# A change to a kernel

A Trainium2 kernel in raw Bass. Each change is traced through the code before it is run; then its result is given, and at the end why.

## The inputs

From the reference program:

~~~python
D_MODEL = 1024
BATCH = 1
SEQ = 256
DEPTH = 2
N_A = DEPTH // 2
N_B = DEPTH - N_A
POOL_WINDOWS = (2, 4, 8, 16)
POOL_GROUP = D_MODEL // len(POOL_WINDOWS)
N_HEADS = 16
HEAD_DIM = 64
N_KV_GROUPS = 4
HEADS_PER_GROUP = N_HEADS // N_KV_GROUPS
CMP_STRIDE = 16
CMP_LEN = 2 * CMP_STRIDE
CMP_HIDDEN = 128
SLC_BLOCK = 64
N_SELECT = 16
WINDOW = 512
Q_BLOCK = 64
N_BRANCH = 3
ROPE_THETA = 500000.0
ROT_DIM = HEAD_DIM // 4
D_FF = 2816
CONV_W = 3
PLE_DIM = 256
EPS = 1e-6
NEG = -1e30
FORCE_SCORE = 1e4
GRID_W = 64
CTX_LEN = 256
N_MOD = 6
SSD_HEADS = 16
SSD_HEAD_DIM = 64
SSD_INNER = SSD_HEADS * SSD_HEAD_DIM
SSD_GROUPS = 4
SSD_STATE = 128
SSD_CONV = 5
SSD_CHUNK = 128
SSD_BC = SSD_GROUPS * SSD_STATE
SSD_CONV_DIM = SSD_INNER + 2 * SSD_BC
SSD_STATE_COLS = SSD_CONV_DIM + 2 * SSD_HEADS
CF_CH = 1024
CF_KERNEL = 31
AB_IN = SSD_INNER + SSD_STATE_COLS + 2 * CF_CH
AB_OUT = SSD_INNER + CF_CH
HG_HEADS = 8
HG_DK = 128
HG_DV = D_MODEL // HG_HEADS
HG_KEY = HG_HEADS * HG_DK
def setup_inputs(seed=0):
    out = dict(first_inputs(seed))
    for name, value in second_inputs(seed + 1).items():
        if name != "x":
            out[name + "_2"] = value
    return out
def setup_inputs(seed=0):
    import zlib
    import numpy as np
    out = dict(_drawn_inputs(seed))
    spreads = {}
    factors = {'cmp_pos_k': 4.206,
     'cf_dw_b_2': 3.074,
     'cf_ln_b_2': 3.688,
     'hg_lb_2': 19.452,
     'norm_kv': 2.987,
     'ssd_conv_b_2': 3.086}
    for name, (base, spread) in spreads.items():
        noise = np.random.default_rng([zlib.crc32(name.encode()), seed]).standard_normal(out[name].shape)
        drawn = base * np.exp(spread * noise) if base else spread * noise
        out[name] = jnp.asarray(drawn.astype(out[name].dtype))
    for name, factor in factors.items():
        out[name] = (out[name] * factor).astype(out[name].dtype)
    return out
~~~

## The kernel

This version passes the check below. Parts that the changes do not touch are left out, as marked.

~~~python
from collections import namedtuple
from contextlib import ExitStack, contextmanager
import numpy as np
import concourse.bass as bass
from concourse import mybir
F32 = mybir.dt.float32
F32R = mybir.dt.float32r
BF16 = mybir.dt.bfloat16
I32 = mybir.dt.int32
U32 = mybir.dt.uint32
ALU = mybir.AluOpType
ACT = mybir.ActivationFunctionType
AX = mybir.AxisListType
P = 128
D = 1024
KD = D // P
T = 256
# ... lines 18 to 22 left out
WINDOWS = (2, 4, 8, 16)
MAXWIN = max(WINDOWS)
# ... lines 25 to 28 left out
CMP_STRIDE, CMP_LEN = 16, 32
# ... lines 30 to 34 left out
def stage_semaphores(k, stage, *names):
    sems = [k.nc.alloc_semaphore(f"{stage}_{n}") for n in names]
    k.clear_finished()
    yield sems
    k.finished = sems
class Kit:
# ... lines 41 to 49 left out
    def sb(self, name, shape, dtype=F32):
        return self.ctx.enter_context(self.nc.sbuf_tensor(name, shape, dtype))
# ... lines 52 to 64 left out
        def one(s, i):
            n = first + s
            at = n % RING
            sp.wait_ge(used, i * (RING // per * mult) + base + (s // per + 1) * mult)
            sp.dma_start(self.ring[:, at], self.weights[n + RING + i * RING]).then_inc(self.landed[at], 16)
        if rounds > 1:
            with sp.Fori(0, rounds) as i:
                for s in range(RING):
                    one(s, i)
        else:
            rounds = 0
        for s in range(rounds * RING, count):
            one(s, 0)
    def slot(self, pe, n, i=0):
        at = n % RING
        pe.wait_ge(self.landed[at], 16 * (n // RING + 1) + i * 16)
        return self.ring[:, at]
NORM_SEMS = ("squared", "summed", "rooted", "normed")
NORM_BANK = 7
def norm_scalar(k, act, sems, x, n):
    squared, summed, rooted, _ = sems
    for t in range(KD):
        act.activation(k.sq[:, t, 0:n], x[:, t, :], ACT.Square).then_inc(squared, 1)
    act.wait_ge(summed, 1)
    act.activation(k.root[:, 0:n], k.ps[:, NORM_BANK, 0:n], ACT.Sqrt, scale=1.0 / D, bias=k.eps[:, 0:1]).then_inc(rooted, 1)
def norm_tensor(k, pe, sems, n):
    squared, summed, _, _ = sems
    for t in range(KD):
# ... lines 93 to 104 stand in the diff
    k.ones = k.sb("ones", [P, P])
    k.ident = k.sb("ident", [P, P])
    k.eps = k.sb("eps", [P, 1])
    k.sq = k.sb("sq", [P, KD, T2])
    k.root = k.sb("root", [P, T2])
    k.rstd = k.sb("rstd", [P, T2])
    k.h = k.sb("h", [P, KD, T2])
def constants(k, loads):
    nc = k.nc
    with stage_semaphores(k, "constants", "cleared") as (cleared,), nc.Block(name="constants") as block:
        @block.sync
        def _(sp):
            for (to, of), landed in zip(loads, (k.x_landed, k.gains_landed)):
                sp.dma_start(to, of).then_inc(landed, 16)
        @block.gpsimd
        def _(pool):
            pool.memset(k.ones[:, :], 1.0)
            pool.memset(k.eps[:, :], EPS)
            pool.memset(k.ident[:, :], 0.0).then_inc(cleared, 1)
            pool.wait_ge(cleared, 1)
            pool.affine_select(out=k.ident[:, :], in_=k.ident[:, :], compare_op=ALU.not_equal, fill=1.0,
                               base=0, pattern=[[-1, P]], channel_multiplier=1)
def pool_mixer(k, x, gain, scale, rcount_in, rest):
    nc = k.nc
    first = k.take(2)
    with ExitStack() as local:
        hp = local.enter_context(nc.sbuf_tensor("pool_h", [P, KD, MAXWIN + T], F32))
        wa = local.enter_context(nc.sbuf_tensor("pool_wa", [P, KD, MAXWIN + T], F32))
# ... lines 133 to 152 stand in the diff
                k.prefill(sp)
                for to, of in rest:
                    sp.dma_start(to, of).then_inc(rest_loaded, 16)
                k.refill(sp, first, 2, mixed, mult=4)
                sp.wait_ge(rest_loaded, 16 * len(rest))
            @block.scalar
            def _(act):
                act.activation(k.root[:, 0:1], k.ones[:, 0:1], ACT.Square)
                act.wait_ge(k.x_landed, 16)
                norm_scalar(k, act, norm, x, T)
            @block.vector
            def _(dve):
                for b in (hp, wa, wb):
# ... lines 166 to 172 stand in the diff
                    tiles = slice(first, last)
                    dve.tensor_tensor(padded(dst, tiles), padded(src, tiles), shifted(src, tiles, WINDOWS[gi] // 2), ALU.add)
# ... lines 175 to 209 stand in the diff
                            mm = pe.matmul(k.ps[:, mt, 0:T], w[:, 4 * gg + 2 * m + c, :],
                                           u[:, gi * gt + c, :], start=(c == 0), stop=(c == 1))
                        mm.then_inc(mixed, 1)
def product_of_parts(pe, out, w, x, start, stop):
    (w_hi, w_lo), (x_hi, x_lo) = w, x
    pe.matmul(out, w_hi, x_hi, start=start, stop=False)
    pe.matmul(out, w_hi, x_lo, start=False, stop=False)
    return pe.matmul(out, w_lo, x_hi, start=False, stop=stop)
def conv_ffn(k, x, gain, taps, name):
    nc = k.nc
    DOWN_PAIRS = KF // 2
    UNITS = 2 * (KF + DOWN_PAIRS)
    first = k.take(UNITS)
    YB = 2
    WB = 4
    BANKS = 4
    PLAIN = 3
    AHEAD = 6
    with ExitStack() as local:
        def sb(nm, shape, dtype=F32):
            return local.enter_context(nc.sbuf_tensor(f"{name}_{nm}", shape, dtype))
        h_hi = sb("h_hi", [P, KD, T], F32R)
        h_lo = sb("h_lo", [P, KD, T], F32R)
        hid = sb("hid", [P, 2, KF, T], F32R)
        x_hi, x_lo = hid[:, 0, KF - KD:, :], hid[:, 1, KF - KD:, :]
        y = k.h[:, 0:2 * YB, T:T2].rearrange("p (b h) t -> p b h t", h=2)
        v = k.h[:, 2 * YB:4 * YB, T:T2].rearrange("p (b h) t -> p b h t", h=2)
        w_hi = sb("w_hi", [P, WB, TILES, P], F32R)
        w_lo = sb("w_lo", [P, WB, TILES, P], F32R)
        with stage_semaphores(k, name, *NORM_SEMS, "x_rounded", "x_split", "rounded", "h_split", "used", "w_rounded", "w_split",
                              "scaled", "based", "conved", "gated", "made", "hid_rounded", "hidden", "summed_down") as sems, \
                nc.Block(name=name, no_gpsimd_drain=True) as block:
            norm, (x_rounded, x_split, rounded, h_split, used, w_rounded, w_split, scaled, based, conved, gated, made, hid_rounded,
                   hidden, down_done) = sems[:4], sems[4:]
# ... lines 244 to 248 left out
            def _(sp):
                k.refill(sp, first, UNITS, w_split)
            @block.tensor
            def _(pe):
# ... lines 253 to 269 left out
                norm_tensor(k, pe, norm, T)
# ... lines 271 to 287 left out
            def _(act):
# ... lines 289 to 293 left out
                def round_x(t):
                    act.mul(x_hi[:, t, :], x[:, t, :], gain[:, t:t + 1]).then_inc(x_rounded, 1)
# ... lines 296 to 300 left out
                for t in range(KD):
                    act.activation(k.sq[:, t, 0:T], x[:, t, :], ACT.Square).then_inc(norm[0], 1)
                for u in range(2, 5):
                    split(u)
                act.wait_ge(norm[1], 1)
                act.activation(k.root[:, 0:T], k.ps[:, NORM_BANK, 0:T], ACT.Sqrt, scale=1.0 / D, bias=k.eps[:, 0:1]).then_inc(norm[2], 1)
                split(5)
                for t in range(KD):
                    act.wait_ge(norm[3], t + 1)
# ... lines 310 to 332 left out
            def _(dve):
                def split(u):
                    if u < UNITS:
                        dve.wait_ge(w_rounded, u + 1)
                        dve.tensor_tensor(w_lo[:, u % WB], k.ring[:, (first + u) % RING], w_hi[:, u % WB], ALU.subtract
                                          ).then_inc(w_split, 1)
                def split_x(t):
                    dve.wait_ge(x_rounded, t + 1)
                    dve.scalar_tensor_tensor(x_lo[:, t, :], x[:, t, :], gain[:, t:t + 1], x_hi[:, t, :], ALU.mult, ALU.subtract
                                             ).then_inc(x_split, 1)
                def norm_x(t):
                    dve.scalar_tensor_tensor(k.h[:, t, 0:T], x[:, t, :], gain[:, t:t + 1], k.rstd[:, 0:T], ALU.mult, ALU.mult
                                             ).then_inc(norm[3], 1)
                def split_h(t):
                    dve.wait_ge(rounded, t + 1)
                    dve.tensor_tensor(h_lo[:, t, :], k.h[:, t, 0:T], h_hi[:, t, :], ALU.subtract).then_inc(h_split, 1)
# ... lines 349 to 354 left out
                dve.wait_ge(norm[2], 1)
# ... lines 356 to 364 left out
                def scale(p):
                    dve.wait_ge(used, 2 * p + 2)
                    dve.tensor_tensor(v[:, p % YB, :, :], k.ps[:, p % BANKS, :].rearrange("p (h t) -> p h t", h=2),
                                      k.rstd[:, 0:T].unsqueeze(1).broadcast_to([P, 2, T]), ALU.mult).then_inc(scaled, 1)
                    dve.drain()
                scale(0)
                for p in range(KF):
# ... lines 372 to 391 left out
                    dve.tensor_tensor(hid[:, 1, p], y[:, p % YB, 0], hid[:, 0, p], ALU.subtract).then_inc(hidden, 1)
# ... lines 393 to 398 left out
def ple(k, x, gain, p_in, name, context=None, scale=None):
# ... lines 400 to 403 left out
    order = [gate_slots + 1, gate_slots + 2, proj_slots, proj_slots + 1] + [gate_slots + m for m in range(3, KD)]
    own, other = slice(T, T2), slice(0, T)
    BEFORE = KD // 2 if context is not None else 1
    with ExitStack() as local:
        def sb(nm, shape, dtype=F32):
            return local.enter_context(nc.sbuf_tensor(f"{name}_{nm}", shape, dtype))
# ... lines 410 to 415 left out
        with stage_semaphores(k, name, "loaded", "p_rounded", "p_split", "x_scaled", "x_rounded", "x_split", "squared", "summed",
                              "rooted", "w_rounded", "w_split", "product", "used", "scaled", "gated", "added",
                              "next_squared", "next_summed", "next_rooted", "cleared", "c_squared", "c_summed", "c_rooted") as sems, \
                nc.Block(name=name, no_gpsimd_drain=True) as block:
            (loaded, p_rounded, p_split, x_scaled, x_rounded, x_split, squared, summed, rooted, w_rounded, w_split, product, used,
             scaled, gated, added, next_squared, next_summed, next_rooted, cleared, c_squared, c_summed, c_rooted) = sems
            @block.sync
            def _(sp):
                sp.dma_start(pt[:, :, :], p_in).then_inc(loaded, 16)
                k.refill(sp, gate_slots, 1, product)
                k.refill(sp, gate_slots + 1, 2, w_split)
                k.refill(sp, proj_slots, 2, w_split, base=2)
                k.refill(sp, gate_slots + 3, KD - 3, w_split, base=4)
            @block.tensor
            def _(pe):
                def parts(i, at):
                    return w_hi[:, i % WB, at, :], w_lo[:, i % WB, at, :]
                def gates(m):
                    i = order.index(gate_slots + m)
# ... lines 435 to 443 left out
                def project(h):
                    i = order.index(proj_slots + h)
# ... lines 446 to 452 left out
                def next_sums(tiles):
                    for t in tiles:
# ... lines 455 to 485 left out
            def _(act):
                def cast(i):
                    if i >= WB:
                        act.wait_ge(used, i - WB + 1)
                    act.copy(w_hi[:, i % WB], k.slot(act, order[i])).then_inc(w_rounded, 1)
# ... lines 491 to 503 left out
                for t in range(KD):
                    act.mul(x_hi[:, t, :], x[:, t, :], gain[:, t:t + 1]).then_inc(x_rounded, 1)
# ... lines 506 to 514 left out
                act.wait_ge(loaded, 16)
# ... lines 516 to 530 left out
                for m in range(3, KD):
                    if m + 4 < len(order):
# ... lines 533 to 548 left out
            def _(dve):
                def split(i):
                    dve.wait_ge(w_rounded, i + 1)
                    dve.tensor_tensor(w_lo[:, i % WB], k.ring[:, order[i] % RING], w_hi[:, i % WB], ALU.subtract).then_inc(w_split, 1)
                def apply_root(m):
                    if m:
                        dve.wait_ge(used, order.index(gate_slots + m) + 1)
# ... lines 556 to 564 left out
                for t in range(KD):
                    dve.tensor_scalar(k.h[:, t, own], x[:, t, :], gain[:, t:t + 1], None, ALU.mult).then_inc(x_scaled, 1)
# ... lines 567 to 569 left out
                for t in range(KD):
                    dve.wait_ge(x_rounded, t + 1)
                    dve.tensor_tensor(x_lo[:, t, :], k.h[:, t, own], x_hi[:, t, :], ALU.subtract).then_inc(x_split, 1)
# ... lines 573 to 578 left out
                dve.tensor_tensor(pt_lo[:, :, :], pt[:, :, :], pt_hi[:, :, :], ALU.subtract).then_inc(p_split, 1)
# ... lines 580 to 592 left out
                for m in range(3, KD):
                    if m + 4 < len(order):
# ... lines 595 to 601 left out
def nsa(k, x, gain_kv, gain_q, pos, rope, gate_w_in, cmp_w1_in, cmp_small_in, masks_in, modulated):
# ... lines 603 to 609 left out
    with local:
        def sb(name, shape, dtype=F32):
            return local.enter_context(nc.sbuf_tensor(name, shape, dtype))
        qn = sb("qn", [P, PAIRS, T])
        attn = qn
        with ExitStack() as tmp:
            def tb(name, shape, dtype=F32):
                return tmp.enter_context(nc.sbuf_tensor(name, shape, dtype))
# ... lines 618 to 651 left out
            with stage_semaphores(k, "nsa", "normed", "loaded", "w1_loaded", "cleared", "q_normed", "used", "angled", "sined",
# ... lines 653 to 655 left out
                                  "weighted", "turned", "c_turned", "pt_kept", "ptc_kept", "mixed", "out_kept") as sems, \
                    nc.Block(name="nsa", no_gpsimd_drain=True) as block:
                (normed, loaded, w1_loaded, cleared, q_normed, used, angled, sined,
# ... lines 659 to 661 left out
                       weighted, turned, c_turned, pt_kept, ptc_kept, mixed, out_kept) = sems
# ... lines 663 to 678 left out
                def _(sp):
                    for to, of in ((posf[:, :], pos), (small[:, :], cmp_small_in), (masks[:, :], masks_in),
                                   (gate_w[:, :, :], gate_w_in)):
                        sp.dma_start(to, of).then_inc(loaded, 16)
                    sp.dma_start(w1[:, :, :, :], cmp_w1_in).then_inc(w1_loaded, 16)
                    k.refill(sp, first, NK + NV + PAIRS, used)
                @block.gpsimd
                def _(pool):
                    pool.memset(vc[:, :, :], 0.0)
                    pool.memset(sc[:, :, :, :], 0.0)
                    pool.tensor_copy(ident_b[:, :], k.ident[:, :])
                    pool.wait_ge(loaded, 16 * LOADS)
                    pool.tensor_copy(mask_b[:, :], masks[:, 0:P])
                    pool.tensor_copy(cmask_b[:, :, :].rearrange("p q c -> p (q c)"), masks[:, P:P + 2 * NCMP])
                    pool.drain()
                    pool.sem_inc(cleared, 1)
                @block.tensor
                def _(pe):
# ... lines 697 to 744 left out
                    def weigh_branches():
                        pe.wait_ge(q_normed, KD)
                        pe.wait_ge(kc_roped, 1)
                        pe.wait_ge(loaded, 16 * LOADS)
# ... lines 749 to 783 left out
                    def scores(m):
# ... lines 785 to 791 left out
                        def rows(half):
                            return slice(half * HD, (half + 1) * HD)
# ... lines 794 to 800 left out
                        for qt, at, nk in ((0, S0, P), (1, S1, T)):
# ... lines 802 to 805 left out
                            for half in range(2):
                                to = k.ps[:, at + half, 0:2 * nk].rearrange("p (b t) -> p b t", b=2)[:, :, qt * P:(qt + 1) * P]
                                mm = pe.matmul(to, ident_b[:, :], mask_b[:, :].unsqueeze(1).broadcast_to([P, 2, P]),
# ... lines 809 to 838 left out
                    def mix(m):
# ... lines 840 to 853 left out
                        mm.then_inc(mixed, 1)
                    each_round(scores, project, turn_in, cross, mix, turn_rest)
                @block.scalar
                def _(act):
# ... lines 858 to 906 left out
                    def keep_turned(m):
                        act.wait_ge(turned, 3 * m + 1)
                        if m >= 2:
                            act.wait_ge(mixed, m - 1)
# ... lines 911 to 921 left out
                def _(dve):
# ... lines 923 to 933 left out
                    dve.wait_ge(loaded, 16 * LOADS)
# ... lines 935 to 938 left out
                    for part, quarter in ((0, 0.25), (1, 0.0)):
# ... lines 940 to 944 left out
                        dve.tensor_scalar(turns, turns, magic, None, ALU.subtract)
# ... lines 946 to 955 left out
                    def shift_blocks(m):
                        a, j = m // 2, m % 2
                        dve.wait_ge(used, m + 1)
                        for half in range(2):
                            rows = slice(half * HD, (half + 1) * HD)
                            for c0 in range(2):
                                ad = dve.tensor_tensor(
# ... lines 963 to 965 left out
                                    pos_emb[rows, a, c0, :].unsqueeze(1).broadcast_to([HD, NCMP, CMP_STRIDE]), ALU.add)
# ... lines 967 to 985 left out
                    ends = [cs[:, i, :].rearrange("p (c s) -> p c s", s=CMP_STRIDE)[:, 1:, CMP_STRIDE - 1]
                            .unsqueeze(1).broadcast_to([P, 2, NCMP]) for i in range(2)]
                    spin(kc[:, :, :], kc_raw[:, :, :], k.ps[:, CROSS, 0:2 * NCMP].rearrange("p (j c) -> p j c", j=2),
                         ends[0], ends[1], (kc_spun[:, 0], kc_spun[:, 1])).then_inc(kc_roped, 1)
                    def squeezed(at):
                        return sc[:, at].rearrange("p q (h c) -> p h q c", c=32)[:, :, :, 0:NCMP]
                    def tops(m):
# ... lines 993 to 1000 left out
                        dve.tensor_tensor(squeezed(m % 2), own, ctop[:, :, :].unsqueeze(3).broadcast_to([P, 2, QT, NCMP]), ALU.add
# ... lines 1002 to 1011 left out
                    def weigh(m):
# ... lines 1013 to 1017 left out
                        for qt in range(QT):
                            dve.tensor_tensor(own[:, :, qt, :], own[:, :, qt, :], ok[:, qt, :].unsqueeze(1).broadcast_to([P, 2, NCMP]),
# ... lines 1020 to 1038 left out
                        dve.tensor_tensor(own, own, total[:, :, :, 0].rearrange("p q h -> p h q").unsqueeze(3)
                                          .broadcast_to([P, 2, QT, NCMP]), ALU.mult).then_inc(weighted, 1)
                    def keep_out(m):
                        dve.wait_ge(mixed, m + 1)
# ... lines 1043 to 1052 left out
        linear_residual(k, "attn_out", o_slots, attn, T, x, slice(0, T), modulated)
def linear_residual(k, name, first, inp, n, x, x_cols, modulated):
# ... lines 1055 to 1057 left out
    with ExitStack() as local:
        def sb(nm, shape, dtype=F32):
            return local.enter_context(nc.sbuf_tensor(f"{name}_{nm}", shape, dtype))
        padded, rows = sb("cond", [P, KD, MOD_CG]), sb("rows", [P, MOD_RUN])
        in_hi, in_lo = sb("in_hi", [P, TILES, n], F32R), sb("in_lo", [P, TILES, n], F32R)
        w_hi, w_lo = sb("w_hi", [P, WB, TILES, P], F32R), sb("w_lo", [P, WB, TILES, P], F32R)
        with stage_semaphores(k, name, "product", "added", "mod_ready", "mod_used", "mod_taken", "mod_turned",
                              "w_rounded", "w_split", "in_rounded", "in_split") as sems, \
                nc.Block(name=name, no_gpsimd_drain=True) as block:
            (product, added, mod_ready, mod_used, mod_taken, mod_turned, w_rounded, w_split, in_rounded, in_split) = sems
            PER = 1 + MOD_PER
            @block.sync
            def _(sp):
                for m in range(KD):
                    for i in range(PER):
                        at = first + m * PER + i
                        if i < 2:
                            sp.wait_ge(mod_used if i else product, m + 1)
                        sp.dma_start(k.ring[:, at % RING], k.weights[at + RING]).then_inc(k.landed[at % RING], 16)
            @block.scalar
            def _(act):
                def round_w(m):
                    if m > WB:
                        act.wait_ge(product, m - WB + 1)
                    act.copy(w_hi[:, m % WB], k.slot(act, first + m * PER)).then_inc(w_rounded, 1)
                round_w(1)
                for t in range(0, TILES, 2):
                    act.copy(in_hi[:, t:t + 2, :], inp[:, t:t + 2, :]).then_inc(in_rounded, 1)
                act.activation(padded[:, :, 0:2], cond, ACT.Silu).then_inc(mod_ready, 1)
                for m in range(2, KD):
                    round_w(m)
                act.wait_ge(mod_used, KD)
                act.copy(rows[:, :], k.ps[:, MOD_BANK, :]).then_inc(mod_taken, 1)
            @block.tensor
            def _(pe):
                def mod_part(m):
                    def parts(i):
                        return k.slot(pe, first + m * PER + 1 + i)[:, :, :].rearrange("p a f -> p (a f)")
                    mod_product(k, pe, padded, parts, MOD_BANK, m).then_inc(mod_used, 1)
# ... lines 1097 to 1120 left out
            def _(dve):
                def split_w(m):
                    dve.wait_ge(w_rounded, m)
                    dve.tensor_tensor(w_lo[:, m % WB], k.ring[:, (first + m * PER) % RING], w_hi[:, m % WB], ALU.subtract
                                      ).then_inc(w_split, 1)
                def add(m):
                    dve.wait_ge(product, m + 1)
                    dve.tensor_tensor(x[:, m, x_cols], k.ps[:, m % BANKS, 0:n], x[:, m, x_cols], ALU.add).then_inc(added, 1)
                dve.memset(padded[:, :, 2:], 0.0).then_inc(mod_ready, 1)
                split_w(1)
                for t in range(0, TILES, 2):
                    dve.wait_ge(in_rounded, t // 2 + 1)
                    dve.tensor_tensor(in_lo[:, t:t + 2, :], inp[:, t:t + 2, :], in_hi[:, t:t + 2, :], ALU.subtract).then_inc(in_split, 1)
                add(0)
                for m in range(1, KD):
                    if m + 1 < KD:
                        split_w(m + 1)
                    if m == KD - 1:
                        dve.wait_ge(mod_turned, 1)
                        mod_keep(k, dve, 0, TURN_BANK, bias, mods, weights, gains)
                    add(m)
# ... lines 1142 to 1173 left out
def first_block_arrays(a):
# ... lines 1175 to 1191 left out
    d["pos_in"] = np.broadcast_to(a["positions"][0].astype(np.int32), (P, T))
# ... lines 1193 to 1199 left out
def first_block_shape_constants():
    d = {}
    t = np.arange(T)
    rc = np.stack([1.0 / np.minimum(t + 1, w) for w in WINDOWS]).astype(np.float32)
    d["rcount_in"] = np.broadcast_to(rc, (P, 4, T))
# ... lines 1205 to 1229 left out
XBC = (SH * SP_ + 2 * SG * SN) // P
# ... lines 1231 to 1242 left out
def final_scale_store(k, x, gain, out):
    nc = k.nc
    PER = 2
    with stage_semaphores(k, "final", "normed", "stored") as (normed, stored), nc.Block(name="final") as block:
        @block.vector
        def _(dve):
            for t in range(KD):
                dve.scalar_tensor_tensor(x[:, t, :], x[:, t, :], gain[:, t:t + 1], k.rstd[:, 0:T], ALU.mult, ALU.mult).then_inc(normed, 1)
        @block.sync
        def _(sp):
            for t in range(0, KD, PER):
                sp.wait_ge(normed, t + PER)
                sp.dma_start(out[:, t:t + PER, :], x[:, t:t + PER, :]).then_inc(stored, 16)
            sp.wait_ge(stored, 16 * (KD // PER))
MOD_CG, MOD_RUN = 32, 512
MOD_PER = P // MOD_CG * MOD_RUN // D
MOD_BANKS = N_MOD * D * MOD_CG // (MOD_RUN * P)
MOD_LATE = 2 * MOD_BANKS - 1
def mod_groups_in(step):
    return 2 if step < 4 else 1 if step < 36 else 0
def mod_product(k, pe, padded, w, bank, t):
    for j in range(P // MOD_CG):
# ... lines 1265 to 1267 left out
        mm = pe.matmul(k.ps[j * MOD_CG:(j + 1) * MOD_CG, bank, :], padded[:, t, :], of[:, at % D:at % D + MOD_RUN],
# ... lines 1269 to 1274 left out
def mod_keep(k, dve, n, bank, bias, mods, weights, gains):
    layer, third = divmod(n, MOD_BANKS)
    for q in range(MOD_RUN // P):
        tiles = slice(third * 16 + q, (third + 1) * 16, 4)
        of = k.ps[:, bank, q * P:(q + 1) * P].rearrange("p (j r) -> p j r", r=MOD_CG)[:, :, 0:2]
        b = bias[:, layer * N_MOD * KD:(layer + 1) * N_MOD * KD][:, tiles].unsqueeze(2).broadcast_to([P, P // MOD_CG, 2])
        last = dve.tensor_tensor(mods[:, layer, tiles, :], of, b, ALU.add)
    for which, scale in ((0, 1), (1, 4)):
        if scale // 2 == third:
# ... lines 1284 to 1287 left out
            last = dve.tensor_tensor(o, o, weights[which][:, layer * KD:(layer + 1) * KD].unsqueeze(2).broadcast_to([P, KD, 2]),
                                     ALU.mult)
    return last
def mod_norm_vector(k, dve, x, segs, gain, made):
    for t in range(KD):
        for j, s in enumerate(segs):
            dve.scalar_tensor_tensor(k.h[:, t, j * T:(j + 1) * T], x[:, t, s * T:(s + 1) * T], gain[:, t, s:s + 1],
                                     k.rstd[:, j * T:(j + 1) * T], ALU.mult, ALU.mult).then_inc(made, 1)
def mod_norm_shift(k, act, segs, shift, made, ready, col_major=False):
    for t in range(KD):
        for j, s in enumerate(segs):
# ... lines 1299 to 1308 left out
    of = ap[:, t, j * T:(j + 1) * T]
    return of.rearrange("p (w r) -> p r w", r=ROWS) if by_column and j else of
def token_order(k, t, j, by_column):
    of = k.h[:, t, j * T:(j + 1) * T]
# ... lines 1313 to 1321 left out
def mod_norm_split(k, dve, x, gain, shift, made, rounded, h_hi, h_lo, h_split, by_column=False, behind=None):
    for t in range(KD + 1):
        if t < KD:
            for j in range(SEGS):
                own = slice(j * T, (j + 1) * T)
                dve.scalar_tensor_tensor(k.h[:, t, own], x[:, t, own], gain[:, t, j:j + 1], k.rstd[:, own],
# ... lines 1328 to 1330 left out
        if t:
            for j in range(SEGS):
                dve.wait_ge(rounded, (t - 1) * SEGS + j + 1)
                last = dve.scalar_tensor_tensor(segment(h_lo, t - 1, j, by_column), token_order(k, t - 1, j, by_column),
# ... lines 1335 to 1352 left out
def even_in(k, x, col, first_gain, gain, shift, zs, xbc, dt, late_u, cond, padded, mod_bias, mods, weights, gains, tri, scan):
# ... lines 1354 to 1369 left out
    with ExitStack() as local:
        def sb(name, shape, dtype=F32):
            return local.enter_context(nc.sbuf_tensor(f"even_{name}", shape, dtype))
# ... lines 1373 to 1379 left out
        with stage_semaphores(k, "even_in", "first_normed", "made", "rounded", "h_split", "used", "w_rounded", "w_split",
                              "gated", "freed", "based", "conved", "u_made", "dt_across", "dt_shifted", "dt_product",
                              "tap_scaled", "tap_added", "mod_used", "mod_taken", "mod_turned", "mod_kept", "mod_ready",
                              "cleared", "dt_abs", "a_ready", "dt_log", "la_ready", "across", "ac_rounded", "rows_made", "sums") as sems, \
                nc.Block(name="even_in", no_gpsimd_drain=True) as block:
            (first_normed, made, rounded, h_split, used, w_rounded, w_split, gated, freed, based, conved,
             u_made, dt_across, dt_shifted, dt_product, tap_scaled, tap_added, mod_used, mod_taken, mod_turned, mod_kept, mod_ready,
             cleared, dt_abs, a_ready, dt_log, la_ready, across, ac_rounded, rows_made, sums) = sems
# ... lines 1388 to 1395 left out
            def whole(step, after):
                ends = first_mod + [MOD_LATE * KD]
                return [p for p in range(MOD_LATE) if 0 <= step - after < NM and ends[step - after] < (p + 1) * KD <= ends[step - after + 1]]
            @block.sync
            def _(sp):
                def load(n):
                    sp.dma_start(k.ring[:, n % RING], k.weights[n + RING]).then_inc(k.landed[n % RING], 16)
                for n in range(NM):
                    sp.wait_ge(w_split, 2 * (n + 1))
                    load(at_slot[n])
                    for i in range(first_mod[n], first_mod[n] + mod_groups_in(n)):
                        sp.wait_ge(mod_used, i + 1)
                        for slot in range(MOD_PER):
                            load(at_mod[i] + slot)
            @block.tensor
            def _(pe):
# ... lines 1412 to 1436 left out
                for n in range(NM):
# ... lines 1438 to 1461 left out
                    for i in range(first_mod[n], first_mod[n] + mod_groups_in(n)):
# ... lines 1463 to 1469 left out
                        mod_product(k, pe, padded, w, (4, 7)[p % 2], t).then_inc(mod_used, 1)
# ... lines 1471 to 1476 left out
            def _(act):
# ... lines 1478 to 1513 left out
                act.activation(padded[:, :, 0:2], cond, ACT.Silu).then_inc(mod_ready, 1)
# ... lines 1515 to 1556 left out
            def _(pool):
                pool.memset(scan.ac_t[:, :, :].bitcast(F32), 0.0)
                pool.tensor_copy(scan.ident_b[:, :], k.ident[:, :])
                pool.drain()
                pool.sem_inc(cleared, 1)
                pool.wait_ge(h_split, KD)
                for n, (m, j) in enumerate(shared):
                    pool.wait_ge(tap_scaled, n + 1)
                    if j == CFK // 2:
                        pool.sem_inc(tap_added, 1)
                        continue
                    for o, of in tap_parts(scaled[n % 2], cf[:, m], j):
                        pool.tensor_tensor(o, of, o, ALU.add)
                    pool.drain()
                    pool.sem_inc(tap_added, 1)
            @block.vector
            def _(dve):
                def split(g):
                    if g < 2 * NM:
                        n, half = divmod(g, 2)
                        dve.wait_ge(w_rounded, g + 1)
                        dve.tensor_tensor(w_lo[:, g % WB], k.ring[:, at_slot[n] % RING, half * HALF:(half + 1) * HALF, :],
                                          w_hi[:, g % WB], ALU.subtract).then_inc(w_split, 1)
# ... lines 1580 to 1589 left out
                dve.memset(padded[:, :, 2:], 0.0).then_inc(mod_ready, 1)
# ... lines 1591 to 1621 left out
                def decay_logs():
# ... lines 1623 to 1627 left out
                    dve.tensor_tensor(scan.la.rearrange("p t d h -> p t (d h)"), dt[:, :, :],
                                      scan.aneg.unsqueeze(1).broadcast_to([P, TT, 2 * SH]), ALU.mult).then_inc(la_ready, 1)
# ... lines 1630 to 1646 left out
                for t in range(KD + 1):
# ... lines 1648 to 1651 left out
                    if t:
                        for j in range(SEGS):
                            dve.wait_ge(rounded, (t - 1) * SEGS + j + 1)
                            last = dve.scalar_tensor_tensor(segment(h_lo, t - 1, j, False), token_order(k, t - 1, j, False),
# ... lines 1656 to 1661 left out
                for t in range(KD):
                    last = dve.scalar_tensor_tensor(x[:, t, own], x[:, t, own], first_gain[:, t:t + 1], k.rstd[:, other], ALU.mult, ALU.mult)
# ... lines 1664 to 1693 left out
                for m in range(XBC):
# ... lines 1695 to 1702 left out
                    for j in (0, 1, 3, 4):
                        s = j - SCONV // 2
                        lo, hi = max(0, -s), max(0, s)
                        last = dve.scalar_tensor_tensor(
# ... lines 1707 to 1715 left out
def ssd(k, col, dt, late_u, zs, xbc, scan):
# ... lines 1717 to 1728 left out
        j, m, of = pooled[i], LATE_POOLED, late_u[:, LATE_POOLED - LATE_ALONE, :]
# ... lines 1730 to 1739 left out
    with ExitStack() as local:
        def sb(name, shape, dtype=F32):
            return local.enter_context(nc.sbuf_tensor(name, shape, dtype))
# ... lines 1743 to 1755 left out
        with stage_semaphores(k, "ssd", "turned", "kept", "decayed", "late_scaled", "late_added", "rows", "expd", "mixed",
                              "summed", "added", "xdt_made", "xw_made", "faded", "z_gated", "z_squared") as sems, \
                nc.Block(name="ssd", no_gpsimd_drain=True) as block:
            (turned, kept, decayed, late_scaled, late_added, rows, expd, mixed, summed, added, xdt_made, xw_made, faded, z_gated, z_squared) = sems
# ... lines 1760 to 1762 left out
            def _(pe):
# ... lines 1764 to 1772 left out
                def front(u):
# ... lines 1774 to 1786 left out
                    if u >= 2:
                        pe.wait_ge(mixed, u - 1)
                    pe.matmul(k.ps[:, 4 + u % 2, 0:P], bf[:, g, c * P:(c + 1) * P], cf_[:, g, c * P:(c + 1) * P],
                              start=True, stop=True).then_inc(rows, 1)
                def back(u):
# ... lines 1792 to 1795 left out
                    pe.wait_ge(mixed, u + 1)
# ... lines 1797 to 1834 left out
            def _(pool):
# ... lines 1836 to 1840 left out
                def weigh(i):
# ... lines 1842 to 1845 left out
                    pool.tensor_tensor(heads(xw[:, i % 2, :]), heads(xdt[:, i % 2, :]),
                                       to_end[:, c, d, :].unsqueeze(2).broadcast_to([P, SH, SP_]), ALU.mult).then_inc(xw_made, 1)
# ... lines 1848 to 1893 left out
            def _(dve):
# ... lines 1895 to 1902 left out
                def spread(i):
# ... lines 1904 to 1906 left out
                    dve.tensor_tensor(heads(xdt[:, i % 2, :]), heads(xs_tok[:, c, :]),
                                      dt4[:, c, d, :].unsqueeze(2).broadcast_to([P, SH, SP_]), ALU.mult).then_inc(xdt_made, 1)
# ... lines 1909 to 1961 left out
def even_out(k, x, col, zs, cf, gate, late):
    nc = k.nc
    first = k.take(2 * KD)
    gain, ln_g, ln_b = col("ssd_norm_g"), col("ln_g"), col("ln_b")
    part, c_root = zs[:, 0:2, :], zs[:, 2, :]
    HALF, WB, BANKS, NS = TILES // 2, 3, 4, 2 * KD
    with ExitStack() as local:
        def sb(name, shape, dtype=F32):
            return local.enter_context(nc.sbuf_tensor(f"even_out_{name}", shape, dtype))
# ... lines 1971 to 1974 left out
        with stage_semaphores(k, "even_out", "w_rounded", "w_split", "used", "z_rounded", "z_split",
# ... lines 1976 to 1980 left out
            def _(sp):
                sp.dma_start(late[0], late[1]).then_inc(late_landed, 16)
                k.refill(sp, first, NS, w_split, mult=2)
                sp.wait_ge(late_landed, 16)
# ... lines 1985 to 2068 left out
            def _(dve):
# ... lines 2070 to 2078 left out
                def take_product(n):
# ... lines 2080 to 2086 left out
                    for s in range(SEGS):
                        xs = x[:, m, s * T:(s + 1) * T]
                        last = dve.scalar_tensor_tensor(xs, of[:, s * T:(s + 1) * T], gate[:, m, s:s + 1], xs, ALU.mult, ALU.add)
# ... lines 2090 to 2142 left out
def moe(k, x, segs, gain, shift, gate, router_w, router_b, slot_number, tok_number, hbm, name):
# ... lines 2144 to 2151 left out
    with ExitStack() as local:
        def sb(nm, shape, dtype=F32):
            return local.enter_context(nc.sbuf_tensor(f"{name}_{nm}", shape, dtype))
# ... lines 2155 to 2161 left out
        with nc.sbuf_tensor(f"{name}_token_rows", [P, tt_n, D], F32) as rows:
# ... lines 2163 to 2169 left out
def moe_route(k, x, segs, gain, shift, router_w, router_b, name, n, tt_n, comb, place, chosen, late, most, rows, rows_hbm, rows_stored):
    nc = k.nc
    with ExitStack() as local:
        def sb(nm, shape, dtype=F32):
            return local.enter_context(nc.sbuf_tensor(f"{name}_{nm}", shape, dtype))
# ... lines 2175 to 2187 left out
            def _(sp):
                for tt in range(tt_n):
                    sp.wait_ge(kept, 2 * tt + 2)
                    sp.dma_start(rows_hbm[tt * P:(tt + 1) * P, :], rows[:, tt, :]).then_inc(rows_stored, 16)
# ... lines 2192 to 2220 left out
            def _(act):
                mod_norm_shift(k, act, segs, shift, made, ready)
                act.wait_ge(routed, 1)
                act.activation(across[:, :], k.ps[0:EXPERTS, 6, 0:n], ACT.Sigmoid).then_inc(scored, 1)
                for u in range(UNITS):
                    act.wait_ge(turned, u + 1)
                    act.copy(rows[:, u // 2, u % 2 * 512:(u % 2 + 1) * 512], k.ps[:, u % BANKS, :]).then_inc(kept, 1)
# ... lines 2228 to 2286 left out
def moe_experts(k, name, tt_n, first, comb, place, chosen, pick, share, slot_number, tok_number, rows_hbm, y_hbm, rows_stored,
# ... lines 2288 to 2290 left out
    with ExitStack() as local:
        def sb(nm, shape, dtype=F32):
            return local.enter_context(nc.sbuf_tensor(f"{name}_{nm}", shape, dtype))
# ... lines 2294 to 2329 left out
            def _(sp):
                count = EXPERTS if first + EXPERTS * RING + RING <= k.n_slots else EXPERTS - 1
                def one(s, e):
                    sp.wait_ge(w_split, e * RING + s + 1)
                    at = (first + s) % RING
                    sp.dma_start(k.ring[:, at], k.weights[first + s + RING + e * RING]).then_inc(k.landed[at], 16)
                with sp.Fori(0, count) as e:
                    for s in range(RING):
                        one(s, e)
                if count < EXPERTS:
                    for s in range(k.n_slots - first - EXPERTS * RING):
                        one(s, EXPERTS - 1)
            @block.gpsimd
            def _(pool):
                def fetch(e):
                    s = e % 2
                    pool.wait_ge(idx_made, e + 1)
                    pool.indirect_dma_start(out=got[:, s, :], out_offset=None, in_=rows_hbm,
                                            in_offset=bass.IndirectOffsetOnAxis(ap=idx[:, s:s + 1], axis=0)
                                            ).then_inc(landed_rows[s], 16)
                pool.wait_ge(rows_stored, 16 * tt_n)
                for e in range(2):
                    fetch(e)
                for e in range(-1, EXPERTS):
                    if e == EXPERTS - 1:
                        pool.wait_ge(rows_picked, 1)
                        pool.wait_ge(y_stored, 16 * (EXPERTS - 1))
                        for tt in range(tt_n):
                            pool.indirect_dma_start(out=lower[:, tt, :], out_offset=None, in_=y_hbm[0:(EXPERTS - 1) * P, :],
                                                    in_offset=bass.IndirectOffsetOnAxis(ap=pick[:, 1, tt:tt + 1], axis=0)
                                                    ).then_inc(got_lower[tt], 16)
                    if e + 3 < EXPERTS:
                        pool.wait_ge(own_turned, (e + 2) * 2)
                        fetch(e + 3)
                    if e >= 0:
                        if e < EXPERTS - 1:
                            pool.wait_ge(y_taken, e + 1)
                            pool.dma_start(y_hbm[e * P:(e + 1) * P, :], y[:, :]).then_inc(y_stored, 16)
                pool.wait_ge(y_last, 16)
# ... lines 2369 to 2582 left out
def moe_combine(k, x, segs, gate, name, n, tt_n, first, pick, share, rows, y_hbm, late, fullest, lower, got_lower):
# ... lines 2584 to 2587 left out
    with ExitStack() as local:
        def sb(nm, shape):
            return local.enter_context(nc.sbuf_tensor(f"{name}_late_{nm}", shape, F32))
# ... lines 2591 to 2600 left out
            def _(pool):
                for tt in range(tt_n):
                    pool.indirect_dma_start(out=rows[:, tt, :], out_offset=None, in_=y_hbm,
                                            in_offset=bass.IndirectOffsetOnAxis(ap=pick[:, 0, tt:tt + 1], axis=0)
                                            ).then_inc(got[tt], 16)
            @block.sync
            def _(sp):
                with sp.If(fullest > P):
                    sp.sem_inc(down, KD)
                    def read_expert(e, gu_at, down_at):
                        sp.wait_ge(down, e * KD + KD)
                        for s in range(KD):
                            sp.dma_start(own_w[:, s], k.weights[first + gu_at + s + e * RING]).then_inc(read, 16)
                        for s in range(KE):
                            sp.dma_start(own_w[:, KD + s], k.weights[first + down_at + s + e * RING]).then_inc(read, 16)
                    read_expert(0, 0, 2 * KD)
                    with sp.Fori(1, EXPERTS - 1) as e:
                        read_expert(e, KD - RING, 2 * KD)
                    read_expert(EXPERTS - 1, KD - RING, KD)
# ... lines 2620 to 2661 left out
            def _(act):
                with act.If(fullest > P):
                    with act.Fori(0, EXPERTS) as e:
                        for m in range(KE):
                            act.wait_ge(product, e * KE + m + 1)
                            act.wait_ge(hidden, e * KE + m + 1)
                            act.activation(act_g[:, m % 2, :], k.ps[:, m % 2, 0:n], ACT.Silu).then_inc(gated, 1)
                def square(j, m):
                    s = segs[j]
                    act.wait_ge(x_made, j * KD + m + 1)
                    act.activation(squares(j)[:, m, :], x[:, m, s * T:(s + 1) * T], ACT.Square).then_inc(squared, 1)
                def root(j):
                    act.wait_ge(summed, j + 1)
                    act.activation(k.root[:, j * T:(j + 1) * T], k.ps[:, j, 0:T], ACT.Sqrt, scale=1.0 / D, bias=k.eps[:, 0:1]
                                   ).then_inc(rooted, 1)
                for tt in range(tt_n):
                    act.wait_ge(got_lower[tt], 16)
                    act.mul(lower[:, tt, :], lower[:, tt, :], share[:, 1, tt:tt + 1]).then_inc(scaled, 1)
                act.activation(k.root[:, 0:1], k.eps[:, 0:1], ACT.Sqrt)
                for j in range(len(segs)):
                    for m in range(KD):
                        square(j, m)
                for j in range(len(segs)):
                    root(j)
# ... lines 2686 to 2728 left out
def odd_mixer(k, x, col, gain, shift, gate, hmask, reset):
# ... lines 2730 to 2732 left out
    with outer:
        def sb(name, shape, dtype=F32):
            return outer.enter_context(nc.sbuf_tensor(name, shape, dtype))
# ... lines 2736 to 2739 left out
        with ExitStack() as local:
            def tb(name, shape, dtype=F32):
                return local.enter_context(nc.sbuf_tensor(name, shape, dtype))
# ... lines 2743 to 2770 left out
            with stage_semaphores(k, "odd", "made", "rounded", "h_split", "used", "w_rounded", "w_split",
# ... lines 2772 to 2778 left out
                def tiles(h):
# ... lines 2780 to 2786 left out
                def order(d):
# ... lines 2788 to 2792 left out
                def _(sp):
                    k.refill(sp, in_slots, NS, w_split)
                @block.gpsimd
                def _(pool):
                    pool.memset(unit[:, :], 0.0)
                    pool.drain()
                    pool.memset(unit[:, GH - 1:GH], 1.0).then_inc(unit_made, 1)
# ... lines 2800 to 3200 left out
def second_block_stream(a):
# ... lines 3202 to 3206 left out
    tiles = out_tiles(np.concatenate([w[:, :dt0], w[:, cf0:]], axis=1))
    v0, g0 = 8 + XBC, 8 + XBC + 8
    order = [i for m in range(8) for i in (v0 + m, g0 + m)] + list(range(8 + XBC))
# ... lines 3210 to 3270 left out
def second_block(k, x, col, rope, tri, hmask, reset, slot_number, tok_number, modulated, late, stop=None):
# ... lines 3272 to 3277 left out
    with k.nc.sbuf_tensor("zs", [P, KD, T2], F32) as zs:
        cf = k.h
        with k.nc.sbuf_tensor("dt", [P, TT, 2 * SH], F32) as dt, k.nc.sbuf_tensor("xbc", [P, XBC, T2], F32) as xbc:
            padded = xbc[:, XBC - 2, 0:KD * MOD_CG].rearrange("p (t r) -> p t r", t=KD)
            late_u = late[0].rearrange("p (m t) -> p m t", m=2)
            with ExitStack() as ahead:
                def kept(name, shape, dtype):
                    return ahead.enter_context(k.nc.sbuf_tensor(name, shape, dtype))
# ... lines 3286 to 3305 left out
def build_program(nc, ins, out, n_slots, col_at):
    with ExitStack() as ctx:
# ... lines 3308 to 3327 left out
        with nc.sbuf_tensor("cols_first", [P, n_first], F32) as small_first:
# ... lines 3329 to 3370 left out
~~~

## The check

Each version is built for the chip and then run in the instruction-level simulator with its race detector on. The run must end, and the outputs must be finite and agree with the reference within bounds. A version can fail by a data race, a semaphore race, a deadlock, NaN or inf, wrong values, a read of memory that it has not written, or a refusal by the build. The simulator fills memory that was never written with NaN and refuses most reads of bytes that still belong to an earlier tile. The race detector takes semaphore waits and drains, with what follows from them, as order. Queue order serves between TensorE's matmuls and transposes, except in the row-tile case below; on another engine it does not order a compute instruction's write after an earlier compute instruction's read, whatever the distance. It also counts as data races, when nothing orders them, two engines on one PSUM bank and 32-partition quadrant, reads included; two matmuls from different row tiles of one tiling mode into one bank and quadrant; and two Pool instructions in which different Q7 cores both read or both write the same 16 partitions, the cores being counted from each operand's start partition. A wait on an engine's compute instruction covers its earlier compute instructions. Most reads of SBUF or PSUM bytes last written under another tensor's name are refused, padding included.

## Change 1, to the kernel above

~~~diff
--- before.py
+++ after.py
@@ -93,12 +93,12 @@
         pe.wait_ge(squared, t + 1)
         mm = pe.matmul(k.ps[:, NORM_BANK, 0:n], k.ones[:, :], k.sq[:, t, 0:n], start=(t == 0), stop=(t == KD - 1))
     mm.then_inc(summed, 1)
-def norm_vector(k, dve, sems, x, h, gain, n, tiles=range(KD)):
+def norm_vector(k, dve, sems, x, h, gain, n):
     _, _, rooted, normed = sems
     dve.wait_ge(rooted, 1)
     dve.reciprocal(k.rstd[:, 0:n], k.root[:, 0:n])
     dve.drain()
-    for t in tiles:
+    for t in range(KD):
         dve.scalar_tensor_tensor(h[:, t, :], x[:, t, :], gain[:, t:t + 1], k.rstd[:, 0:n],
                                  ALU.mult, ALU.mult).then_inc(normed, 1)
 def shared_buffers(k):
@@ -133,20 +133,22 @@
         wb = local.enter_context(nc.sbuf_tensor("pool_wb", [P, KD, MAXWIN + T], F32))
         u = local.enter_context(nc.sbuf_tensor("pool_u", [P, KD, T], F32))
         rcount = local.enter_context(nc.sbuf_tensor("pool_rcount", [P, len(WINDOWS), T], F32))
-        with stage_semaphores(k, "pool", *NORM_SEMS, "loaded", "rest_loaded", "u_ready", "last_ready", "mixed") as sems, \
+        with stage_semaphores(k, "pool", *NORM_SEMS, "loaded", "rest_loaded", "u_ready", "mixed") as sems, \
                 nc.Block(name="pool_mixer", no_gpsimd_drain=True) as block:
-            norm, (loaded, rest_loaded, u_ready, last_ready, mixed) = sems[:4], sems[4:]
-            gt, LAST = KD // len(WINDOWS), len(WINDOWS) - 1
-            order = [0, 1, LAST, 2]
+            norm, (loaded, rest_loaded, u_ready, mixed) = sems[:4], sems[4:]
+            gt = KD // len(WINDOWS)
             def padded(of, tiles):
                 return of[:, tiles, MAXWIN:]
             def shifted(of, tiles, by):
                 return of[:, tiles, MAXWIN - by:MAXWIN - by + T]
-            def difference(engine, gi, of):
-                tiles = slice(gi * gt, (gi + 1) * gt)
-                engine.tensor_tensor(u[:, tiles, :], padded(of, tiles), rcount[:, gi, :].unsqueeze(1).broadcast_to([P, gt, T]), ALU.mult)
-                engine.drain()
-                return engine.tensor_tensor(u[:, tiles, :], u[:, tiles, :], padded(hp, tiles), ALU.subtract)
+            def difference(dve, gi, of):
+                w, tiles = WINDOWS[gi], slice(gi * gt, (gi + 1) * gt)
+                ends = rcount[:, gi, T // 2:T // 2 + gt * MAXWIN].rearrange("p (t c) -> p t c", t=gt)[:, :, 0:w - 1]
+                dve.tensor_tensor(ends, of[:, tiles, MAXWIN:MAXWIN + w - 1],
+                                  rcount[:, gi, 0:w - 1].unsqueeze(1).broadcast_to([P, gt, w - 1]), ALU.mult)
+                dve.scalar_tensor_tensor(u[:, tiles, :], padded(of, tiles), 1.0 / w, padded(hp, tiles), ALU.mult, ALU.subtract)
+                dve.drain()
+                return dve.tensor_tensor(u[:, tiles, 0:w - 1], ends, hp[:, tiles, MAXWIN:MAXWIN + w - 1], ALU.subtract)
             @block.sync
             def _(sp):
                 sp.dma_start(rcount[:, :, :], rcount_in).then_inc(loaded, 16)
@@ -166,7 +168,7 @@
                     dve.memset(b[:, :, 0:MAXWIN], 0.0)
                 dve.wait_ge(k.x_landed, 16)
                 dve.wait_ge(k.gains_landed, 16)
-                norm_vector(k, dve, norm, x, hp[:, :, MAXWIN:], gain, T, (6, 7, 0, 1, 2, 3, 4, 5))
+                norm_vector(k, dve, norm, x, hp[:, :, MAXWIN:], gain, T)
                 dve.drain()
                 dve.wait_ge(loaded, 16)
                 def add_window(gi, first, last, src, dst):
@@ -175,35 +177,24 @@
                     dve.drain()
                 add_window(0, 0, 2, hp, wa)
                 difference(dve, 0, wa).then_inc(u_ready, 1)
-                add_window(0, 2, 6, hp, wa)
-                add_window(1, 2, 6, wa, wb)
+                add_window(0, 2, KD, hp, wa)
+                add_window(1, 2, KD, wa, wb)
                 difference(dve, 1, wb).then_inc(u_ready, 1)
-                add_window(2, 4, 6, wb, wa)
+                add_window(2, 4, KD, wb, wa)
                 difference(dve, 2, wa).then_inc(u_ready, 1)
-                for i in range(KD):
-                    m = order[i // gt] * gt + i % gt
-                    dve.wait_ge(mixed, i + 1)
+                add_window(3, 6, KD, wa, wb)
+                difference(dve, 3, wb).then_inc(u_ready, 1)
+                for m in range(KD):
+                    dve.wait_ge(mixed, m + 1)
                     dve.scalar_tensor_tensor(x[:, m, :], k.ps[:, m, 0:T], scale[:, m:m + 1],
                                              x[:, m, :], ALU.mult, ALU.add)
-            @block.gpsimd
-            def _(pool):
-                tiles = slice(LAST * gt, KD)
-                pool.wait_ge(norm[3], gt)
-                for src, dst, w in ((hp, wa, WINDOWS[0]), (wa, wb, WINDOWS[1]), (wb, wa, WINDOWS[2]), (wa, wb, WINDOWS[3])):
-                    pool.tensor_tensor(padded(dst, tiles), padded(src, tiles), shifted(src, tiles, w // 2), ALU.add)
-                    pool.drain()
-                pool.wait_ge(loaded, 16)
-                difference(pool, LAST, wb).then_inc(last_ready, 1)
             @block.tensor
             def _(pe):
                 norm_tensor(k, pe, norm, T)
-                for i, gi in enumerate(order):
+                for gi in range(len(WINDOWS)):
                     s, gg = divmod(gi, 2)
                     w = k.slot(pe, first + s)
-                    if gi == LAST:
-                        pe.wait_ge(last_ready, 1)
-                    else:
-                        pe.wait_ge(u_ready, gi + 1)
+                    pe.wait_ge(u_ready, gi + 1)
                     for m in range(2):
                         mt = gi * gt + m
                         for c in range(2):
~~~

### Trace

1. The hunks in order.
 - `norm_vector` loses `tiles`; its loop is `range(KD)`, over `h`, `x` and the semaphore `normed`.
 - The pool stage loses the semaphore `last_ready` and the names `order` and `LAST`. `difference` now writes `ends`, a view of `rcount`, then `u` twice.
 - The `norm_vector` call drops its tile tuple.
 - The vector block widens `add_window` to `KD`, adds window 3 and its difference, and walks `m` in plain order.
 - The Pool block disappears.
 - The tensor loop takes `gi` 0 to 3 and waits on `u_ready` for every group.

2. `norm_vector`. The loop writes hp tiles 0 to 7, with one increment of `normed` each. The order does not alter any value. The old waiter, `pool.wait_ge(norm[3], gt)`, went with the Pool block, so in this stage nothing waits on that semaphore in the printed lines. The call is followed by `dve.drain()`, so hp is complete before `add_window`. Whether another caller passed `tiles` sits in lines left out; no printed call does.

3. The removed Pool block. Its waits were on norm[3] and `loaded`; its product was u tiles 6:8 plus `last_ready`. The vector engine has its own `dve.wait_ge(loaded, 16)` before any window, and makes u tiles 6:8 in `difference(dve, 3, wb)`. The PE wait on `last_ready` is gone too, so no wait is left without an incrementer. Pool's earlier memsets of ones, eps and ident belong to the constants block and do not move.

4. The geometry of `ends`. Here `gt` = 8 // 4 = 2, so the slice is `rcount[:, gi, 128:160]`, 32 floats, viewed as [P, 2, 16] and cut to [P, 2, w-1]. For w = 16 it touches 128 to 142 and 144 to 158; for w = 2 only 128 and 144. The input `of[:, tiles, 16:16+w-1]` is [P, 2, w-1], and the broadcast `rcount[:, gi, 0:w-1]` has the same shape. Does the write clobber a factor still needed? The only reads of factors are columns 0:w-1, at most 0 to 14, of the same row gi. Columns 128 and up are not read as factors any more, and each row serves one group. The bytes are rcount's own, so no other tensor's name is involved.

5. The three writes in `difference`. Instruction A writes `ends`. B writes u over all 256 columns and reads `of` and hp, not `ends`. `dve.drain()` follows. C reads `ends` and rewrites u columns 0:w-1. C depends on A (read after write) and B (write after write), both before the drain. The Trainium skill's Vector page warns that the automatic pipeline DRAIN does not make a same-engine read after write safe; here the drain is explicit, which the check counts as order. A's own read and write of rcount are disjoint bytes.

6. Does PE see u too early? The increment is attached to C, the returned instruction, and a wait on it covers the earlier ones. C is last to write those tiles, so `u_ready` = gi+1 means group gi is whole.

7. Values. The reference factor is 1/min(t+1, w). For t ≥ w-1 it is 1/w, exact in fp32 for 2, 4, 8, 16; B computes of·(1/w) − hp. The operand order agrees with `split_x`, where in0 is scaled and in1 subtracted. For t < w-1, C gives of·rcount − hp. At w = 2 only t = 0 is patched, with factor 1; at w = 16, t = 0 to 14. Column 15 has factor 1/16 either way. Formula unchanged.

8. The window chain.
 - Window 0 on tiles 0:2: wa = hp + hp shifted by 1; difference 0 reads wa 0:2.
 - Window 0 on 2:8: writes wa 2:8, disjoint from difference 0's read.
 - Window 1 on 2:8: shift 2, wa to wb. Difference 1 reads wb 2:4.
 - Window 2 on 4:8: shift 4, wb to wa. This overwrites wa 4:8, read by window 1; `add_window` ends with `dve.drain()`, so those reads are over. Difference 2 reads wa 4:6.
 - Window 3 on 6:8: shift 8, wa to wb. It overwrites wb 6:8, read by window 2, drained likewise. Difference 1's read of wb 2:4 is elsewhere.
 Tiles 6 and 7 thus get sums of 2, 4, 8 and 16. Shifted reads go back to column 8 at lowest; the memsets of columns 0:16 in hp, wa and wb precede the drain after norm.

9. Does any write in one difference follow an undrained read? C of group 0 may still be reading hp and row 0 of rcount while the next `add_window` writes wa 2:8; these are different bytes. A of the next group writes row gi+1. u tiles differ per group.

10. PE and weights. gi 0, 1 use slot first; gi 2, 3 use first+1; each gi posts two `mixed`. `refill(..., mixed, mult=4)` waits on 4 for the first slot and 8 for the second: at 4, groups 0 and 1 are finished, so the slot is free. gg = gi % 2 still selects the half of the slot. Unit gi 3 gives s=1, gg=1.

11. PSUM. Bank mt is written for mt 0 to 7. Bank 7 earlier held the norm sum, read by ACT's Sqrt. The matmul into bank 7 waits on `u_ready` 4, made by DVE after `rooted`, which the Sqrt increments: ordered. DVE reads bank m after `mixed` ≥ m+1; mt is now produced in ascending order, so count m+1 means bank m exactly. While DVE reads bank m, PE writes only later banks. `start=(c == 0)` begins each group in its own bank.

12. The x update. x[:, m] was read by `norm_vector`, drained, and by ACT's Square, which precedes `summed` and `rooted`. Both are ordered before the write.

13. Legality. All operands are SBUF fp32 starting at partition 0, so the quadrants agree. Patterns are at most three-dimensional, the immediate 1.0/w is an fp32 constant, and an instruction has at most two tensor inputs. No buffer was added. Deadlock: DVE reaches four `u_ready` increments without needing `mixed`; PE's `gi` loop needs only these and landed weights; sync needs `mixed`. No cycle.

14. Weighing. No fault came out of the hunks. The riskiest new access is the scratch in `rcount` with the second write of u; the drain before the last `tensor_tensor` closes it, and the disjoint columns 0:15 and 128:160 protect the factors. The remaining doubt is an unseen caller of `norm_vector`. The forecast is a pass.

Verdict before the run: it passes the check (chance of passing: 94 in 100).

### Result

The version passed the check. It also gave the right result on a Trainium2 chip.

## Why change 1 passed

A near version failed with a data race:

~~~text
RaceCondition: Single-core race (core 0)
WRITE(pool_wa) without proper synchronization with prior op READ(pool_wa) which is DVE instruction #14, but this WRITE is only synchronized with DVE instructions through #13.
Prior Instruction I-138 : DVE TensorScalarPtr out=[dt.float32@pool_u_set:[[2048, 128], [1, 512]]] in=[dt.float32@pool_wa_set+16:[[2176, 128], [272, 2], [1, 256]], 0.5, dt.float32@pool_h_set+16:[[2176, 128], [272, 2], [1, 256]]] op0=AluOpType.mult reverse0=False op1=AluOpType.subtract reverse1=False apply_transpose=False is_tensor_scalar_addr=False is_scalar_tensor_tensor=True is_tensor_tensor_scan=False negate_second_output=False 
[cut]
~~~

From that version to this one:

~~~diff
--- before.py
+++ after.py
@@ -144,7 +144,8 @@
             def difference(dve, gi, of):
                 w, tiles = WINDOWS[gi], slice(gi * gt, (gi + 1) * gt)
+                ends = rcount[:, gi, T // 2:T // 2 + gt * MAXWIN].rearrange("p (t c) -> p t c", t=gt)[:, :, 0:w - 1]
+                dve.tensor_tensor(ends, of[:, tiles, MAXWIN:MAXWIN + w - 1],
+                                  rcount[:, gi, 0:w - 1].unsqueeze(1).broadcast_to([P, gt, w - 1]), ALU.mult)
                 dve.scalar_tensor_tensor(u[:, tiles, :], padded(of, tiles), 1.0 / w, padded(hp, tiles), ALU.mult, ALU.subtract)
-                ends = of[:, tiles, MAXWIN:MAXWIN + w - 1]
-                dve.tensor_tensor(ends, ends, rcount[:, gi, 0:w - 1].unsqueeze(1).broadcast_to([P, gt, w - 1]), ALU.mult)
                 dve.drain()
                 return dve.tensor_tensor(u[:, tiles, 0:w - 1], ends, hp[:, tiles, MAXWIN:MAXWIN + w - 1], ALU.subtract)
~~~

The easiest place to break was the first `w - 1` columns of each group. They need a second product from the same window sums that the `scalar_tensor_tensor` reads, and no drain stands between the two instructions.

The near version put that product in place: `ends = of[:, tiles, MAXWIN:MAXWIN + w - 1]`, written after the `scalar_tensor_tensor` had been issued. The message names the earlier read: DVE instruction #14, I-138, reading `pool_wa` at +16 with scalar 0.5, which is `w` = 2, group 0. The later `WRITE(pool_wa)` was ordered only through #13. Its instruction is cut off; the in-place `tensor_tensor` is likely, since every later window write follows a drain.

The rule comes from the check and the message: on the Vector engine, queue order does not order a write after an earlier read.

Here `ends` lies in `rcount[:, gi, T // 2:T // 2 + gt * MAXWIN]`, columns 128 to 159, apart from the factors read, columns 0 to 14 at most. Both instructions only read `of`, so no write follows that read before `dve.drain()`. The same drain orders the last `tensor_tensor`, which reads `ends` and rewrites `u[:, tiles, 0:w - 1]`. Each `add_window` also ends in a drain before `wa` or `wb` is reused.

The trace in hindsight. Steps 4 and 5 decided it: the scratch bytes are separate from the factors, the `scalar_tensor_tensor` "reads `of` and hp, not `ends`", and the drain orders the last write. Steps 8 and 9 close the reuse of `wa` and `wb`. The trace did not name the in-place write into `of` as the hazard avoided, but its facts exclude it.

Step 10's waits at 4 and 8 rest partly on the left-out head of `refill`, and step 2's doubt about another caller of `norm_vector` on left-out lines; the passing build and simulator run settle both for the check. The chip run gave the right result.

To carry over. When a Vector step patches a few columns of a buffer that the instruction just before it reads, check that the patch goes to other bytes or that a drain or wait follows the read, since the check takes no order for a write after a read from the queue.
